# Completion semaphores for the residual-row reloads in the layer tail (x2 loads, adds and stores)

A Trainium2 kernel in raw Bass, reviewed for correctness before it was run.

## The reference

~~~python
import math
import jax
import jax.numpy as jnp
from jax import lax
import numpy as np
D_MODEL = 1024
BATCH = 1
SEQ = 512
DEPTH = 1
DEC_BATCH = 8
DEC_SEQ = 1
PAST_LEN = 4096
PAGE_SIZE = 128
MIX_WIDTH = D_MODEL
ATTN_WIDTH = MIX_WIDTH // 2
CONV_CH = MIX_WIDTH - ATTN_WIDTH
DIFF_HEADS = 4
V_DIM = ATTN_WIDTH // DIFF_HEADS
QK_DIM = V_DIM // 2
QK_COLS = DIFF_HEADS * 2 * QK_DIM
IN_COLS = 2 * QK_COLS + ATTN_WIDTH + 2 * CONV_CH
CONV_K = 31
ROPE_THETA = 10000.0
Q_BLOCK = 128
N_EXPERTS = 32
TOP_K = 4
D_FF = D_MODEL
SWIGLU_LIMIT = 7.0
SWIGLU_ALPHA = 1.702
EPS = 1e-6
NEG = -1e30
kernel_name = "hymba_conformer_diffattn_moe_step"
def _rmsnorm(x, w):
    xf = x.astype(jnp.float32)
    y = xf * lax.rsqrt(jnp.mean(xf * xf, axis=-1, keepdims=True) + EPS)
    return (y * w.astype(jnp.float32)).astype(x.dtype)
def _layernorm(x, g, b):
    xf = x.astype(jnp.float32)
    mu = jnp.mean(xf, axis=-1, keepdims=True)
    xc = xf - mu
    y = xc * lax.rsqrt(jnp.mean(xc * xc, axis=-1, keepdims=True) + EPS)
    return (y * g.astype(jnp.float32) + b.astype(jnp.float32)).astype(x.dtype)
def _rope(x, pos):
    half = QK_DIM // 2
    inv = jnp.power(ROPE_THETA, -jnp.arange(half, dtype=jnp.float32) / half)
    ang = pos[:, None] * inv[None, :]
    cos = jnp.cos(ang)[None, :, None, None, :]
    sin = jnp.sin(ang)[None, :, None, None, :]
    xf = x.astype(jnp.float32)
    x1, x2 = xf[..., :half], xf[..., half:]
    return jnp.concatenate([x1 * cos - x2 * sin, x2 * cos + x1 * sin], axis=-1).astype(x.dtype)
def _project(x, pos, norm1_w, w_in, q_norm_w, k_norm_w):
    B, S, _ = x.shape
    h = _rmsnorm(x, norm1_w)
    p = h @ w_in
    q = p[..., :QK_COLS].reshape(B, S, DIFF_HEADS, 2, QK_DIM)
    k = p[..., QK_COLS:2 * QK_COLS].reshape(B, S, DIFF_HEADS, 2, QK_DIM)
    v = p[..., 2 * QK_COLS:2 * QK_COLS + ATTN_WIDTH].reshape(B, S, DIFF_HEADS, V_DIM)
    ua = p[..., IN_COLS - 2 * CONV_CH:IN_COLS - CONV_CH]
    ub = p[..., IN_COLS - CONV_CH:]
    u = ua * jax.nn.sigmoid(ub)
    q = _rope(_rmsnorm(q, q_norm_w), pos)
    k = _rope(_rmsnorm(k, k_norm_w), pos)
    return q, k, v, u
def _lambda(lq1, lk1, lq2, lk2, lam_init):
    f = jnp.float32
    return (jnp.exp(jnp.sum(lq1.astype(f) * lk1.astype(f)))
            - jnp.exp(jnp.sum(lq2.astype(f) * lk2.astype(f))) + lam_init)
def _scores(q, k):
    s = jnp.einsum('bqhcd,bkhcd->bhcqk', q, k, preferred_element_type=jnp.float32)
    return s * (QK_DIM ** -0.5)
def _diff_weights(s, lam):
    p = jax.nn.softmax(s, axis=-1)
    return p[:, :, 0] - lam * p[:, :, 1]
def _diff_attn_prompt(q, k, v, lam):
    B, S = q.shape[0], q.shape[1]
    nb = S // Q_BLOCK
    qb = jnp.moveaxis(q.reshape(B, nb, Q_BLOCK, DIFF_HEADS, 2, QK_DIM), 1, 0)
    vf = v.astype(jnp.float32)
    kpos = jnp.arange(S)
    def block(args):
        qblk, i = args
        qpos = i * Q_BLOCK + jnp.arange(Q_BLOCK)
        s = jnp.where(kpos[None, :] <= qpos[:, None], _scores(qblk, k), NEG)
        a = _diff_weights(s, lam)
        return jnp.einsum('bhqk,bkhd->bqhd', a, vf)
    o = lax.map(block, (qb, jnp.arange(nb)))
    return jnp.moveaxis(o, 0, 1).reshape(B, S, DIFF_HEADS, V_DIM)
def _diff_attn_sample(q, k_new, v_new, k_past, v_past, lam):
    sq = q.shape[1]
    n_past = k_past.shape[1]
    causal = jnp.arange(sq)[None, :] <= jnp.arange(sq)[:, None]
    s = jnp.concatenate([_scores(q, k_past), jnp.where(causal, _scores(q, k_new), NEG)], axis=-1)
    a = _diff_weights(s, lam)
    o_past = jnp.einsum('bhqk,bkhd->bqhd', a[..., :n_past], v_past.astype(jnp.float32))
    o_new = jnp.einsum('bhqk,bkhd->bqhd', a[..., n_past:], v_new.astype(jnp.float32))
    return o_past + o_new
def _diff_head_out(o, subln_w, lam_init, dtype):
    B, S = o.shape[0], o.shape[1]
    o = _rmsnorm(o, subln_w) * (1.0 - lam_init)
    return o.reshape(B, S, ATTN_WIDTH).astype(dtype)
def _conv_mixer(u_ext, conv_w, conv_b, ln_g, ln_b):
    y = lax.conv_general_dilated(u_ext, conv_w[:, None, :].astype(u_ext.dtype),
                                 window_strides=(1,), padding='VALID',
                                 dimension_numbers=('NWC', 'WIO', 'NWC'),
                                 feature_group_count=CONV_CH)
    y = y + conv_b.astype(y.dtype)
    return jax.nn.silu(_layernorm(y, ln_g, ln_b))
def _moe(h, router_w, router_b, w_gate_up, b_gate_up, w_down, b_down):
    T, D = h.shape
    logits = (h @ router_w).astype(jnp.float32) + router_b.astype(jnp.float32)
    top_vals, top_idx = lax.top_k(logits, TOP_K)
    gates = jax.nn.softmax(top_vals, axis=-1)
    n_assign = T * TOP_K
    blk = max(8, min(256, n_assign // N_EXPERTS))
    n_blocks = -(-n_assign // blk) + N_EXPERTS
    flat_e = top_idx.reshape(-1).astype(jnp.int32)
    order = jnp.argsort(flat_e)
    sorted_e = flat_e[order]
    tok = (order // TOP_K).astype(jnp.int32)
    counts = jnp.bincount(flat_e, length=N_EXPERTS).astype(jnp.int32)
    padded = (counts + blk - 1) // blk * blk
    pad_end = jnp.cumsum(padded)
    pad_start = pad_end - padded
    start = jnp.cumsum(counts) - counts
    dest = pad_start[sorted_e] + jnp.arange(n_assign, dtype=jnp.int32) - start[sorted_e]
    row_tok = jnp.zeros((n_blocks * blk,), jnp.int32).at[dest].set(tok)
    xs = h[row_tok].reshape(n_blocks, blk, D)
    blk_e = jnp.minimum(jnp.searchsorted(pad_end, jnp.arange(n_blocks, dtype=jnp.int32) * blk,
                                         side='right'), N_EXPERTS - 1)
    def expert_block(args):
        xb, e = args
        gu = xb @ w_gate_up[e] + b_gate_up[e]
        g = jnp.minimum(gu[:, :D_FF], SWIGLU_LIMIT)
        u = jnp.clip(gu[:, D_FF:], -SWIGLU_LIMIT, SWIGLU_LIMIT)
        act = (u + 1) * g * jax.nn.sigmoid(SWIGLU_ALPHA * g)
        return act @ w_down[e] + b_down[e]
    ys = lax.map(expert_block, (xs, blk_e)).reshape(n_blocks * blk, D)
    contrib = ys[dest].astype(jnp.float32) * gates.reshape(-1)[order][:, None]
    return jax.ops.segment_sum(contrib, tok, num_segments=T).astype(h.dtype)
def _layer_tail(x, attn, conv, w_out, norm2_w, router_w, router_b, w_gate_up, b_gate_up, w_down, b_down):
    B, S, D = x.shape
    x = x + jnp.concatenate([attn, conv], axis=-1) @ w_out
    h = _rmsnorm(x, norm2_w).reshape(B * S, D)
    return x + _moe(h, router_w, router_b, w_gate_up, b_gate_up, w_down, b_down).reshape(B, S, D)
def setup_inputs(seed: int = 0) -> dict:
    key = jax.random.key(seed)
    it = iter(list(jax.random.split(key, 32)))
    f32 = jnp.float32
    def nrm(shape, scale):
        return scale * jax.random.normal(next(it), shape, f32)
    n_pages = PAST_LEN // PAGE_SIZE
    n_used = DEC_BATCH * n_pages
    n_phys = n_used + max(1, n_used // 4)
    x_prompt = nrm((BATCH, SEQ, D_MODEL), 1.0)
    x_sample = nrm((DEC_BATCH, DEC_SEQ, D_MODEL), 1.0)
    cache_k = nrm((DEPTH, n_phys, PAGE_SIZE, DIFF_HEADS, 2, QK_DIM), 1.0)
    cache_v = nrm((DEPTH, n_phys, PAGE_SIZE, DIFF_HEADS, V_DIM), 1.0)
    state_conv = nrm((DEPTH, DEC_BATCH, CONV_K - 1, CONV_CH), 0.5)
    page_table = jax.random.permutation(next(it), n_phys)[:n_used].reshape(DEC_BATCH, n_pages).astype(jnp.int32)
    return {
        "x_prompt": x_prompt,
        "x_sample": x_sample,
        "cache_k": cache_k,
        "cache_v": cache_v,
        "state_conv": state_conv,
        "page_table": page_table,
        "norm1_w": 1.0 + nrm((DEPTH, D_MODEL), 0.02),
        "w_in": nrm((DEPTH, D_MODEL, IN_COLS), D_MODEL ** -0.5),
        "q_norm_w": 1.0 + nrm((DEPTH, QK_DIM), 0.02),
        "k_norm_w": 1.0 + nrm((DEPTH, QK_DIM), 0.02),
        "lambda_q1": nrm((DEPTH, QK_DIM), 0.1),
        "lambda_k1": nrm((DEPTH, QK_DIM), 0.1),
        "lambda_q2": nrm((DEPTH, QK_DIM), 0.1),
        "lambda_k2": nrm((DEPTH, QK_DIM), 0.1),
        "subln_w": 1.0 + nrm((DEPTH, V_DIM), 0.02),
        "conv_w": nrm((DEPTH, CONV_K, CONV_CH), CONV_K ** -0.5),
        "conv_b": nrm((DEPTH, CONV_CH), 0.01),
        "conv_ln_g": 1.0 + nrm((DEPTH, CONV_CH), 0.02),
        "conv_ln_b": nrm((DEPTH, CONV_CH), 0.01),
        "w_out": nrm((DEPTH, MIX_WIDTH, D_MODEL), MIX_WIDTH ** -0.5),
        "norm2_w": 1.0 + nrm((DEPTH, D_MODEL), 0.02),
        "router_w": nrm((DEPTH, D_MODEL, N_EXPERTS), D_MODEL ** -0.5),
        "router_b": nrm((DEPTH, N_EXPERTS), 0.01),
        "w_gate_up": nrm((DEPTH, N_EXPERTS, D_MODEL, 2 * D_FF), D_MODEL ** -0.5),
        "b_gate_up": nrm((DEPTH, N_EXPERTS, 2 * D_FF), 0.01),
        "w_down": nrm((DEPTH, N_EXPERTS, D_FF, D_MODEL), D_FF ** -0.5),
        "b_down": nrm((DEPTH, N_EXPERTS, D_MODEL), 0.01),
    }
def reference(x_prompt, x_sample, cache_k, cache_v, state_conv, page_table, norm1_w, w_in,
              q_norm_w, k_norm_w, lambda_q1, lambda_k1, lambda_q2, lambda_k2, subln_w,
              conv_w, conv_b, conv_ln_g, conv_ln_b, w_out, norm2_w, router_w, router_b,
              w_gate_up, b_gate_up, w_down, b_down):
    bs, ss = x_sample.shape[0], x_sample.shape[1]
    n_past = page_table.shape[1] * cache_k.shape[2]
    pos_p = jnp.arange(x_prompt.shape[1], dtype=jnp.float32)
    pos_s = n_past + jnp.arange(ss, dtype=jnp.float32)
    xp, xs = x_prompt, x_sample
    kp_l, vp_l, cp_l, ks_l, vs_l, cs_l = [], [], [], [], [], []
    for l in range(DEPTH):
        lam_init = 0.8 - 0.6 * math.exp(-0.3 * l)
        lam = _lambda(lambda_q1[l], lambda_k1[l], lambda_q2[l], lambda_k2[l], lam_init)
        tail = (w_out[l], norm2_w[l], router_w[l], router_b[l], w_gate_up[l], b_gate_up[l], w_down[l], b_down[l])
        conv_p = (conv_w[l], conv_b[l], conv_ln_g[l], conv_ln_b[l])
        q, k, v, u = _project(xp, pos_p, norm1_w[l], w_in[l], q_norm_w[l], k_norm_w[l])
        attn = _diff_head_out(_diff_attn_prompt(q, k, v, lam), subln_w[l], lam_init, xp.dtype)
        u_ext = jnp.pad(u, ((0, 0), (CONV_K - 1, 0), (0, 0)))
        conv = _conv_mixer(u_ext, *conv_p)
        xp = _layer_tail(xp, attn, conv, *tail)
        kp_l.append(k)
        vp_l.append(v)
        cp_l.append(u_ext[:, -(CONV_K - 1):])
        q, k, v, u = _project(xs, pos_s, norm1_w[l], w_in[l], q_norm_w[l], k_norm_w[l])
        k_past = cache_k[l][page_table].reshape(bs, n_past, DIFF_HEADS, 2, QK_DIM)
        v_past = cache_v[l][page_table].reshape(bs, n_past, DIFF_HEADS, V_DIM)
        attn = _diff_head_out(_diff_attn_sample(q, k, v, k_past, v_past, lam), subln_w[l], lam_init, xs.dtype)
        u_ext = jnp.concatenate([state_conv[l].astype(u.dtype), u], axis=1)
        conv = _conv_mixer(u_ext, *conv_p)
        xs = _layer_tail(xs, attn, conv, *tail)
        ks_l.append(k)
        vs_l.append(v)
        cs_l.append(u_ext[:, -(CONV_K - 1):])
    new_k_prompt = jnp.stack(kp_l)
    new_v_prompt = jnp.stack(vp_l)
    new_conv_prompt = jnp.stack(cp_l)
    new_k_sample = jnp.stack(ks_l)
    new_v_sample = jnp.stack(vs_l)
    new_conv_sample = jnp.stack(cs_l)
    return (xp, xs, new_k_prompt, new_v_prompt, new_conv_prompt, new_k_sample, new_v_sample, new_conv_sample)
_drawn_inputs = setup_inputs
def setup_inputs(seed=0):
    import zlib
    import numpy as np
    out = dict(_drawn_inputs(seed))
    spreads = {}
    factors = {'b_gate_up': 8.0, 'b_down': 8.0}
    for name, (base, spread) in spreads.items():
        noise = np.random.default_rng([zlib.crc32(name.encode()), seed]).standard_normal(out[name].shape)
        drawn = base * np.exp(spread * noise) if base else spread * noise
        out[name] = jnp.asarray(drawn.astype(out[name].dtype))
    for name, factor in factors.items():
        out[name] = (out[name] * factor).astype(out[name].dtype)
    return out
~~~

## The kernel before

This version failed with a semaphore race:

~~~text
SemaphoreRace: DVE (I-8657) waits for semaphore $141 xw_loaded >= 16, which can be met by Activation (I-2931) (incremented it to 16) and also by Activation (I-2932) (incremented it to 32): on hardware the wait may pass after either.
~~~

Parts that the change does not touch are left out, as marked.

~~~python
import math
import numpy as np
import concourse.bass as bass
from concourse import mybir
from contextlib import ExitStack
P = 128
D = 1024
KT = D // P
SEQ, NB = 512, 8
TOK = SEQ + NB
TILES = SEQ // P
H, C, QD, VD = 4, 2, 64, 128
HC = H * C
AW = H * VD
CH = 512
CT = CH // P
TAPS = 31
PAGES, PAGE = 32, 128
GP = 2
NG = PAGES // GP
RING = 4
IN_COLS = 2560
E, TOPK, F = 32, 4, 1024
PAIRS = TOK * TOPK
CAP = P
OVF = PAIRS // CAP
BLOCKS = E + OVF
TCOLS = BLOCKS + 1
UNUSED = 1 << 20
LIMIT, ALPHA = 7.0, 1.702
EPS = 1e-6
NEG = -1e30
SM_SCALE = QD ** -0.5
LAM_INIT = 0.8 - 0.6 * math.exp(0.0)
class Chain:
    def __init__(self, eng, sem, base=0):
        self.eng, self.sem, self.base, self.n = eng, sem, base, 0
    def link(self, ins):
        self.n += 1
        ins.then_inc(self.sem, 1)
        self.eng.wait_ge(self.sem, self.base + self.n)
def hybrid_step(nc, x_prompt, x_sample, cache_k, cache_v, state_conv, page_table, norm1_w, w_in,
                q_norm_w, k_norm_w, lambda_q1, lambda_k1, lambda_q2, lambda_k2, subln_w, conv_w,
# ... lines 44 to 48 left out
    ACT = mybir.ActivationFunctionType
    ALU = mybir.AluOpType
    X = mybir.AxisListType.X
    ctx = ExitStack()
    with ctx:
        def sb(name, shape, dt=fp32):
            return ctx.enter_context(nc.sbuf_tensor(name, shape, dt))
        def sem(name):
            return ctx.enter_context(nc.semaphore(name))
        SLOT = 4096
# ... lines 59 to 141 left out
        PS = [ctx.enter_context(nc.psum_tensor(f"bank{i}", [P, 512], fp32)) for i in range(8)]
# ... lines 143 to 169 left out
        TAIL = [1, 2, 3, 4, 0]
        UNITS = H * TILES
        SCHEDULE = []
# ... lines 173 to 202 left out
                plan(("Q", j), 0)
            if j + 1 < UNITS:
                plan(("Q", j + 1), 0)
            if 0 < j <= UNITS:
                plan(("Q", j - 1), 0)
            if j and j % H == 0:
                plan(("N", j // H), 0)
            if j < UNITS:
                plan(("Q", j), 1)
            if j and j % H == 0:
                plan(("N", j // H), 0, 0)
            if j > 1 and (j - 1) % H == 0:
                plan(("N", (j - 1) // H), 1)
        plan(("V", 0), *[1.6] * (CT + 1))
        for n in range(CT + 1):
            plan(("V", 1), 1)
            plan(("L", 0), 0.8)
        plan(("L", 1), 0.7)
        for n in range(4):
            plan(("W", 1), 0.7)
            plan(("L", 1), 0.7)
        for s in range(1, TILES):
            for n in range(4):
                plan(("R", s), 1)
                plan(("W", s + 1), 1)
            plan(("R", s), 1, 1)
        plan(("R", TILES), *[3.5] * 6)
        FINISH = [("O", 0)] + [("L", 2)] * 5 + [("W", 0)] * 4 + [("R", 0)] * 6
        USES = {"P": {1: "TT", 2: "A", 4: "A", 6: "A", 8: "A", 10: "A", 12: "TT", 13: "T"}, "C": {0: "TTTT"},
                "Q": {0: "AA", 3: "T"}, "N": {4: "T"}, "V": {n: "AATT" for n in range(CT)}, "L": {},
                "W": {0: "A", 2: "A"}, "R": {1: "TT", 5: "AA"}, "O": {}}
        bank_use = {"A": {}, "T": {}}
        used, stage_of = {"A": 0, "T": 0}, {}
        for part in [p for p, _w in SCHEDULE] + FINISH:
            n = stage_of.get(part, 0)
            stage_of[part] = n + 1
            for which in "AT":
                bank_use[which].setdefault(part, [])
            for which in ("T" if part == ("P", 0) and n == 13 else "" if part == ("P", 0) and n == 12
                          else USES[part[0]].get(n, "")):
                bank_use[which][part].append(used[which])
                used[which] += 1
        a_no, t_no = bank_use["A"], bank_use["T"]
        def rows_of(s):
            return NB if s == 0 else P
        def tail_no(s):
            return TAIL.index(s)
        x_rows = [x_sample[:, 0, :]] + [x_prompt[0, n * P:(n + 1) * P, :] for n in range(TILES)]
        row0 = [SEQ] + [n * P for n in range(TILES)]
        v_rows = [v_samp[:, :]] + [v_tok[:, n, :] for n in range(TILES)]
        kc = cache_k[0].rearrange("n p h c d -> n p (h c d)")
        vc = cache_v[0].rearrange("n p h d -> n p (h d)")
        new_k_rows = [new_k_s[0, :, 0].rearrange("b h c d -> b (h c d)")] + \
                     [new_k_p[0, 0, n * P:(n + 1) * P].rearrange("b h c d -> b (h c d)") for n in range(TILES)]
        new_v_rows = [new_v_s[0, :, 0].rearrange("b h d -> b (h d)")] + \
                     [new_v_p[0, 0, n * P:(n + 1) * P].rearrange("b h d -> b (h d)") for n in range(TILES)]
        y_out = [y_sample[:, 0, :]] + [y_prompt[0, n * P:(n + 1) * P, :] for n in range(TILES)]
        a_full, a_free = [sem(f"a_full{n}") for n in range(2)], [sem(f"a_free{n}") for n in range(2)]
        t_full, t_free = [sem(f"t_full{n}") for n in range(2)], [sem(f"t_free{n}") for n in range(2)]
        k_full = [sem(f"k_full{n}") for n in range(RING)]
        v_full = [sem(f"v_full{n}") for n in range(RING)]
        win_in = [sem(f"win_in{n}") for n in range(5)]
        w_full = [sem(f"w_full{n}") for n in range(6)]
        w_used = [sem(f"w_used{n}") for n in range(6)]
        y_loaded = [sem(f"y_loaded{n}") for n in range(2)]
        y_stored = [sem(f"y_stored{n}") for n in range(2)]
        (setup_in, x_loaded, norm1_in, wout_in, xw_loaded, norm2_in, sample_rows_out, pages_in,
         lam_in) = [sem(n) for n in ("setup_in", "x_loaded", "norm1_in", "wout_in", "xw_loaded",
                                     "norm2_in", "sample_rows_out", "pages_in", "lam_in")]
        (pool_consts, rstd_done, h_done, qk_copied, v_copied, eb_done, u_done, ss16_done, r16_done, rot_done,
         k_out, v_out, u_out, state_out, conv_done, sample_conv_done, vecs_done) = [sem(n) for n in (
             "pool_consts", "rstd_done", "h_done", "qk_copied", "v_copied", "eb_done", "u_done", "ss16_done",
             "r16_done", "rot_done", "k_out", "v_out", "u_out", "state_out", "conv_done", "sample_conv_done", "vecs_done")]
        (kmul_done, kred_done, pm_done, small_pe, gm_ready, sub_done, exp_done, es_done, pv_done, u_all,
         coef_done, us_done, qb_in, vn_in, sn_in, cmap_done) = [sem(n) for n in (
             "kmul_done", "kred_done", "pm_done", "small_pe", "gm_ready", "sub_done", "exp_done", "es_done",
             "pv_done", "u_all", "coef_done", "us_done", "qb_in", "vn_in", "sn_in", "cmap_done")]
        (max_done, pexp_done, comb_done, o_full, osq_done, oss_done, or_done, on_done) = [sem(n) for n in (
            "max_done", "pexp_done", "comb_done", "o_full", "osq_done", "oss_done", "or_done", "on_done")]
        (mean_done, zc_done, zsq_done, var_done, vr_done, zn_done, ez_done, mix_done, x2_done, h2_out,
         logits_done, logit_read, gexp_done, gexp_ask, gate_done, rank_done, rank_read, gT_done, gT_copied,
         bd_in, rw_in, x2_out) = [sem(n) for n in (
             "mean_done", "zc_done", "zsq_done", "var_done", "vr_done", "zn_done", "ez_done", "mix_done",
             "x2_done", "h2_out", "logits_done", "logit_read", "gexp_done", "gexp_ask", "gate_done",
             "rank_done", "rank_read", "gT_done", "gT_copied", "bd_in", "rw_in", "x2_out")]
        (ot_done, otsq_done, otss_done, otr_done) = [sem(n) for n in ("ot_done", "otsq_done", "otss_done",
                                                                      "otr_done")]
        ex_done = sem("ex_done")
        (taps_done, fold_done, mask_done) = [sem(n) for n in ("taps_done", "fold_done", "mask_done")]
        (counts_done, addr_done, table_zeroed, table_written, table_in, meta_out, meta_in, bias_in,
         bias_split, fill_done, idx_done, gathered, y_scattered, pair_done) = [sem(n) for n in (
             "counts_done", "addr_done", "table_zeroed", "table_written", "table_in", "meta_out", "meta_in",
             "bias_in", "bias_split", "fill_done", "idx_done", "gathered", "y_scattered", "pair_done")]
        (xt_full, xt_copied, gclip_done, sig_done, act_done, at_full, at_copied, y_front, y_back,
         sel_done) = [sem(n) for n in ("xt_full", "xt_copied", "gclip_done", "sig_done",
                                       "act_done", "at_full", "at_copied", "y_front", "y_back", "sel_done")]
        act_step, dve_step, pool_step, dve_loop_step = [sem(n) for n in ("act_step", "dve_step", "pool_step",
                                                                         "dve_loop_step")]
        block = ctx.enter_context(nc.Block())
        def after(eng, s, value):
            if isinstance(value, int) and value <= 0:
                return
            eng.wait_ge(s, value)
        def t_view(bank, n):
            return bank[:, :].rearrange("p (i n) -> p i n", n=P)[:, :, 0:n]
        def h_T_of(part):
            return h_T2 if part[0] == "P" and part[1] % 2 else h_T
        L_COLS = [(0, SEQ // 2), (SEQ // 2, SEQ // 2), (SEQ, NB)]
        l_sq = k_T[:, 2:4, :].rearrange("p a n -> p (a n)").rearrange("p (c n) -> p c n", c=CT)
        x2_of = [x_in, rot, x_in, rot, x_in]
        def pieces(s, dst, k):
            if s:
                return [(dst, A[k % 2][:, :])]
            return [(dst[:, q * P:(q + 1) * P], A[k % 2][32 * q:32 * q + NB, 0:P]) for q in range(4)]
        def filled(full, k):
            return full[k % 2], k // 2 + 1
        V_LAG = 3
        V_START = 5
        V_OF_STEP = {V_START: (), V_START + 1: (0, 1), **{V_START + g: (g,) for g in range(2, NG)}}
        def run_with_samples(step, stages):
            steps = ((b, g) for b in range(-1, NB + 1) for g in range(NG if b < NB else V_START))
            due = 0
            for part, weight in SCHEDULE:
                next(stages[part], None)
                due += weight
                while due >= 1:
                    for b, g in [x for x in [next(steps, None)] if x]:
                        step(b, g)
                    due -= 1
# ... lines 332 to 334 left out
        FOLD, HALF = 4, SEQ // 2
        ROUNDS = (TAPS + 1) // FOLD
        COLS = HALF + FOLD - 1
# ... lines 338 to 342 left out
        CHUNK_SLOT = [2, 3, 4, 5, 0, 1]
# ... lines 344 to 346 left out
        def _(sp):
            sp.dma_start(x_in[0:NB, :], x_rows[0]).then_inc(x_loaded, 16)
            sp.dma_start(norm_b[:, :], norm1_w[0].partition_broadcast(P)).then_inc(norm1_in, 16)
            for c in range(5):
                cols = slice(c * 512, (c + 1) * 512)
                sp.dma_start(w_in_sb[:, :, cols], w_in[0, :, cols].rearrange("(k p) n -> p k n", p=P)
                             ).then_inc(win_in[c], 16)
            sp.wait_ge(pages_in, 16)
            page_regs = [sp.alloc_register(f"page{p}") for p in range(GP)]
            def load_pages(ring, full, cache, used, first_page, r, need):
# ... lines 357 to 393 left out
            for r in range(RING):
                load_k(0, 0, r, True)
            sp.wait_ge(sample_rows_out, 64)
            load_q(0, True)
            load_q(1, False)
# ... lines 399 to 457 left out
            sp.wait_ge(x2_out, 16 * (TILES + 1))
            for u, s in enumerate(TAIL):
                m, b = rows_of(s), u % 2
                if u >= 2:
                    sp.wait_ge(y_stored[b], 16 * (u // 2))
# ... lines 463 to 466 left out
                sp.dma_start(out_rows[b][0:m, TOPK * D:], x2_rows[r:r + m, :]).then_inc(y_loaded[b], 16)
            for u, s in enumerate(TAIL):
                m, b = rows_of(s), u % 2
                sp.wait_ge(y_stored[b], 16 * (u // 2 + 1))
        @block.gpsimd
        def _(pool):
            V = Chain(pool, pool_step)
# ... lines 474 to 513 left out
            pool.wait_ge(addr_done, 1)
            for u, s in enumerate(TAIL):
                m = rows_of(s)
                for kk in range(TOPK):
                    col = u * TOPK + kk
# ... lines 519 to 566 left out
        def _(act):
            V = Chain(act, act_step)
            act.dma_start(pages_sb[:, :], page_table.rearrange("b n -> (b n)").rearrange("(a n) -> a n", a=1)
                          ).then_inc(pages_in, 16)
            for i, vec in enumerate((lambda_q1, lambda_k1, lambda_q2, lambda_k2)):
                act.dma_start(lam4[:, i, :], vec[0].partition_broadcast(P)).then_inc(lam_in, 16)
            n_in = [0]
            def small(dst, src):
                n_in[0] += 16
                act.dma_start(dst, src).then_inc(setup_in, 16)
            small(vecs[0:4, :], conv_b[0].rearrange("(c p) -> c p", p=P))
            small(vecs[4:8, :], conv_ln_g[0].rearrange("(c p) -> c p", p=P))
# ... lines 579 to 608 left out
            def part_p(s):
                n, a_k, t_k = rows_of(s), a_no[("P", s)], t_no[("P", s)]
                act.wait_ge(x_loaded, 16 * (s + 1))
                if s:
                    act.wait_ge(*filled(t_full, t_no[("P", s - 1)][1]))
# ... lines 614 to 616 left out
                if s < TILES:
                    act.dma_start(x_in[:, :], x_rows[s + 1]).then_inc(x_loaded, 16)
                else:
                    act.dma_start(norm_b[:, :], norm2_w[0].partition_broadcast(P)).then_inc(norm2_in, 16)
                if s > 1:
                    act.wait_ge(*filled(a_full, a_no[("P", s - 2)][4]))
# ... lines 623 to 652 left out
                act.wait_ge(rot_done, s + 1)
                act.dma_start(new_k_rows[s], rot[0:n, AW:]).then_inc(k_out if s else sample_rows_out, 16)
                act.wait_ge(*filled(a_free, a_k[2]))
                act.dma_start(new_v_rows[s], v_rows[s]).then_inc(v_out if s else sample_rows_out, 16)
                if s:
                    cols = slice(row0[s], row0[s] + P)
                    copy_t(t_k[2], q_T[:, :, cols], t_view(T[t_k[2] % 2], P))
                    copy_t(t_k[3], k_T[:, :, cols], t_view(T[t_k[3] % 2], P))
                else:
                    act.dma_start(q_rows[:, :], rot[0:n, 0:AW]).then_inc(sample_rows_out, 16)
                    act.wait_ge(kmul_done, 1)
                    act.dma_start(s_new_rows[:, :], snw[0:n, :]).then_inc(sample_rows_out, 16)
                yield
                act.wait_ge(*filled(a_free, a_k[3]))
# ... lines 667 to 673 left out
                else:
                    copy_t(k, sext[:, :, :, TAPS - 1], t_view(T[k % 2], NB))
                    act.wait_ge(sample_rows_out, 64)
                    act.dma_start(s_new[:, :], s_new_rows.rearrange("b n -> (b n)").rearrange(
                        "(a n) -> a n", a=1)).then_inc(sn_in, 16)
# ... lines 679 to 689 left out
                        if ct < CT - 1:
                            V.link(ins)
                    ins.then_inc(t_free[k % 2], 1)
                yield
            def part_v(half):
                cols = slice(half * HALF, (half + 1) * HALF)
                for u in range(CT + 1):
                    n = CT * half + u
                    if u < CT:
                        after(act, fold_done, n - 1)
                        for r, (bank, full, free, k) in enumerate(conv_banks(half, u)):
                            act.wait_ge(*filled(full, k))
                            nc.scalar.activation(part_sums[n % 2][:, r, :], bank[k % 2][:, 0:COLS], ACT.Copy
                                                 ).then_inc(free[k % 2], 1)
                    if u:
                        act.wait_ge(fold_done, n)
                        act.wait_ge(sample_conv_done, 1)
                        nc.scalar.activation(mix_T[:, H + u - 1, cols], M[:, 0:HALF], ACT.Identity,
                                             bias=vec_T[:, u - 1:u]).then_inc(conv_done, 1)
                    yield
            def part_q(j):
                kw = (j // H + 1) * P
                a_k, k = a_no[("Q", j)], t_no[("Q", j)][0]
                if j == 0:
                    act.wait_ge(*filled(a_full, a_no[("P", TILES)][4]))
                    act.dma_start(w_out_sb, w_out[0].rearrange("(k p) n -> p k n", p=P)).then_inc(wout_in, 16)
                yield
                yield
                act.wait_ge(max_done, j + 1)
                if j == 0:
                    act.wait_ge(rot_done, TILES + 1)
                after(act, comb_done, j)
                for c in range(C):
                    b = a_k[c] % 2
                    nc.scalar.activation(exps[c][:, 0:kw], A[b][:, 0:kw], ACT.Exp, bias=stq[:, 2 + c:3 + c],
                                         scale=SM_SCALE, accum_out=stq[:, 4 + c:5 + c]
                                         ).then_inc(a_free[b], 1)
                yield
                after(act, o_full, j)
                copy_t(k, a_T[:, 0:kw], T[k % 2][:, 0:kw])
                yield
                yield
            def part_n(s):
                act.wait_ge(o_full, H * s)
                if s == 1:
                    act.wait_ge(*filled(t_full, t_no[("P", TILES)][1]))
                else:
                    act.wait_ge(*filled(t_full, t_no[("N", s - 1)][0]))
                nc.scalar.activation(o_tok, O[:, :], ACT.Square).then_inc(osq_done, 1)
                yield
                yield
                act.wait_ge(oss_done, s)
                rstd(stq[:, 16:20], stq[:, 12:16], stq[:, 8:12], 1.0 / VD, or_done)
                yield
                yield
                k = t_no[("N", s)][0]
                copy_t(k, mix_T[:, 0:H, row0[s]:row0[s] + P], t_view(T[k % 2], P), scale=sub_w[:, :])
                yield
            def load_x2(u):
                if u > 1:
                    act.wait_ge(x2_out, 16 * (u - 1))
                act.dma_start(x2_of[u][0:rows_of(TAIL[u]), :], x_rows[TAIL[u]]).then_inc(xw_loaded, 16)
            def part_l(g):
                c0, n = L_COLS[g]
                z, sq = mix_T[:, H:2 * H, c0:c0 + n], l_sq[:, :, 0:n]
                if g == 0:
                    act.wait_ge(o_full, UNITS)
                    load_x2(0)
                    load_x2(1)
                    act.dma_start(bd, b_down[0]).then_inc(bd_in, 16)
                    act.dma_start(r_w, router_w[0].rearrange("(k p) n -> p k n", p=P)).then_inc(rw_in, 16)
                yield
                act.wait_ge(zc_done, g + 1)
                after(act, mix_done, g)
                nc.scalar.activation(sq, z, ACT.Square).then_inc(zsq_done, 1)
                yield
                act.wait_ge(var_done, g + 1)
                rstd(qk[:, 256:256 + n], qk[:, 0:n], O[:, 256:256 + n], 1.0 / CH, vr_done)
                yield
                act.wait_ge(zn_done, g + 1)
                for ct in range(CT):
                    nc.scalar.activation(sq[:, ct, :], z[:, ct, :], ACT.Exp, scale=neg_gb[:, ct:ct + 1],
                                         bias=neg_gb[:, CT + ct:CT + ct + 1]).then_inc(ex_done, 1)
                act.wait_ge(ex_done, CT * (g + 1))
                sigmoid_of_exp(sq).then_inc(ez_done, 1)
                yield
                yield
            def part_w(s):
                if tail_no(s) > 1:
                    load_x2(tail_no(s))
                yield from [None] * 4
            def part_r(s):
                u, n, r, a_k = tail_no(s), rows_of(s), row0[s], a_no[("R", s)]
                hn, x2 = TILES + 1 + u, x2_of[u]
                for k in a_no[("W", s)]:
                    act.wait_ge(*filled(a_free, k))
                act.wait_ge(*filled(t_full, t_no[("R", TAIL[u - 1])][1] if u else t_no[("N", TILES)][0]))
                after(act, h2_out, 16 * u)
                normalise(x2, n)
                yield
                act.wait_ge(h_done, hn + 1)
                act.dma_start(h2_rows[r:r + n, :], h_tok[0:n, :]).then_inc(h2_out, 16)
                if u:
                    act.wait_ge(logits_done, u)
                else:
                    act.wait_ge(*filled(a_full, a_no[("P", TILES)][4]))
                copy_h(("R", s), n)
                yield
                yield
                act.wait_ge(gexp_ask, u + 1)
                nc.scalar.activation(str_[0:n, 4:8], top8[0:n, 0:TOPK], ACT.Exp, bias=str_[0:n, 0:1],
                                     accum_out=str_[0:n, 1:2]).then_inc(gexp_done, 1)
                yield
                yield
                for k in a_k:
                    act.wait_ge(*filled(a_free, k))
                act.dma_start(x2_rows[r:r + n, :], x2[0:n, :]).then_inc(x2_out, 16)
                yield
            def sample_step(b, g):
                if 0 <= b < NB and g == 4:
                    act.wait_ge(sub_done, b + 1)
                    after(act, u_all, b)
                    after(act, es_done, b)
# ... lines 813 to 853 left out
            TB = [PS[6], PS[7]]
# ... lines 855 to 865 left out
            for s, n in ((k_out, TILES), (v_out, TILES), (u_out, 2), (state_out, 1)):
                act.wait_ge(s, 16 * n)
            for u, s in enumerate(TAIL):
                m, b = rows_of(s), u % 2
                act.wait_ge(pair_done, TOPK * (u + 1))
                act.dma_start(y_out[s], out_rows[b][0:m, TOPK * D:]).then_inc(y_stored[b], 16)
        @block.tensor
        def _(pe):
# ... lines 874 to 887 left out
            def part_p(s):
                n, a_k, t_k = rows_of(s), a_no[("P", s)], t_no[("P", s)]
                yield
                transpose_h(("P", s), n, s + 1)
# ... lines 892 to 918 left out
            def part_c(_s):
                t_k = t_no[("C", 0)]
                pe.wait_ge(setup_in, 16 * 11)
                fill_t(t_k[0])
                pe.transpose(T[t_k[0] % 2][:, 0:13], vecs[0:13, :], ident[0:13, 0:13]).then_inc(t_full[t_k[0] % 2], 1)
# ... lines 924 to 1029 left out
            def part_w(s):
                u, n, r, a_k = tail_no(s), rows_of(s), row0[s], a_no[("W", s)]
                pe.wait_ge(mix_done, 3 if s == 0 else 1 if s <= 2 else 2)
                if u == 0:
                    pe.wait_ge(wout_in, 16)
                if s:
                    pe.wait_ge(*filled(t_free, t_no[("N", s)][0]))
# ... lines 1037 to 1047 left out
            def part_r(s):
                u, n, a_k, t_k = tail_no(s), rows_of(s), a_no[("R", s)], t_no[("R", s)]
                yield
                transpose_h(("R", s), n, TILES + 2 + u)
# ... lines 1052 to 1137 left out
            TB = [PS[6], PS[7]]
# ... lines 1139 to 1235 left out
        def _(dve):
            V = Chain(dve, dve_step)
# ... lines 1238 to 1241 left out
            def total(out, src):
                return nc.vector.tensor_reduce(out, src, X, ALU.add)
            dve.wait_ge(lam_in, 64)
            pairs = lam4[:, :, :].rearrange("p (a b) n -> p a b n", a=2)
            V.link(mul(pairs[:, :, 0, :], pairs[:, :, 0, :], pairs[:, :, 1, :]))
# ... lines 1247 to 1257 left out
            nc.vector.scalar_tensor_tensor(cmap[:, 0, :], cmap[:, 1, :], nlam[:, :], cmap[:, 0, :],
                                           ALU.mult, ALU.add).then_inc(cmap_done, 1)
            dve.wait_ge(norm1_in, 16)
            def scale_rows(done, src, n):
                dve.wait_ge(rstd_done, done)
                nc.vector.scalar_tensor_tensor(h_tok[0:n, :], src[0:n, :], stn[0:n, 2:3], norm_b[0:n, :],
                                               ALU.mult, ALU.mult).then_inc(h_done, 1)
            def part_p(s):
                n, a_k, t_k = rows_of(s), a_no[("P", s)], t_no[("P", s)]
                qk3 = qk[0:n, :].rearrange("p (g d) -> p g d", d=QD)
                rot3 = rot[0:n, :].rearrange("p (g d) -> p g d", d=QD)
# ... lines 1269 to 1276 left out
                if s == 1:
                    dve.wait_ge(sample_rows_out, 64)
                if s > 1:
                    dve.wait_ge(k_out, 16 * (s - 1))
# ... lines 1281 to 1285 left out
                if s == 0:
                    dve.wait_ge(setup_in, 16 * 11)
                for i in range(2):
                    V.link(mul(cw[0:n, i, :].rearrange("p (a n) -> p a n", n=32),
# ... lines 1290 to 1338 left out
                for c in range(C):
                    k = a_no[("Q", j)][c]
                    dve.wait_ge(*filled(a_full, k))
                    V.link(nc.vector.reduce_max(stq[:, c:c + 1], A[k % 2][:, 0:kw], X))
                nc.vector.tensor_scalar(stq[:, 2:4], stq[:, 0:2], -SM_SCALE, None, ALU.mult).then_inc(max_done, 1)
                yield
                yield
                for k in a_no[("Q", j)]:
                    dve.wait_ge(*filled(a_free, k))
                V.link(nc.vector.reciprocal(stq[:, 6:8], stq[:, 4:6]))
                V.link(mul(stq[:, 7:8], stq[:, 7:8], nlam[:, :]))
                if j:
                    dve.wait_ge(*filled(t_full, t_no[("Q", j - 1)][0]))
                else:
                    dve.wait_ge(k_out, 16 * TILES)
                    for k in t_no[("P", TILES)][2:4]:
                        dve.wait_ge(*filled(t_full, k))
                V.link(nc.vector.tensor_scalar(a_tok[:, 0:kw], exps[0][:, 0:kw], stq[:, 6:7], None, ALU.mult))
                nc.vector.scalar_tensor_tensor(a_tok[:, 0:kw], exps[1][:, 0:kw], stq[:, 7:8], a_tok[:, 0:kw],
                                               ALU.mult, ALU.add).then_inc(comb_done, 1)
                yield
                yield
            def part_n(s):
                yield
                dve.wait_ge(osq_done, s)
                total(stq[:, 8:12], o_tok.rearrange("p (h n) -> p h n", h=H)).then_inc(oss_done, 1)
                yield
                yield
                dve.wait_ge(or_done, s)
                mul(o_tok.rearrange("p (h n) -> p h n", h=H), O[:, :].rearrange("p (h n) -> p h n", h=H),
                    stq[:, 16:20].unsqueeze(2).to_broadcast([P, H, VD])).then_inc(on_done, 1)
                yield
                yield
            def part_v(half):
                yield from [None] * (CT + 1)
            def part_l(g):
                c0, n = L_COLS[g]
                z, sq = mix_T[:, H:2 * H, c0:c0 + n], l_sq[:, :, 0:n]
                dve.wait_ge(mean_done, g + 1)
                nc.vector.scalar_tensor_tensor(z, O[:, 0:n].unsqueeze(1).to_broadcast([P, CT, n]), -1.0 / CH, z,
                                               ALU.mult, ALU.add).then_inc(zc_done, 1)
                yield
                yield
                dve.wait_ge(vr_done, g + 1)
                mul(z, z, qk[:, 256:256 + n].unsqueeze(1).to_broadcast([P, CT, n])).then_inc(zn_done, 1)
                yield
                dve.wait_ge(ex_done, CT * (g + 1))
                for ct in range(CT):
                    V.link(nc.vector.tensor_scalar(z[:, ct, :], z[:, ct, :], vec_T[:, 4 + ct:5 + ct],
                                                   vec_T[:, 8 + ct:9 + ct], ALU.mult, ALU.add))
                yield
                dve.wait_ge(ez_done, g + 1)
                mul(z, z, sq).then_inc(mix_done, 1)
                yield
            def part_w(s):
                u, n, a_k, x2 = tail_no(s), rows_of(s), a_no[("W", s)], x2_of[tail_no(s)]
                for c in range(2):
                    yield
                    k = a_k[c]
                    dve.wait_ge(*filled(a_full, k))
                    if c == 0:
                        dve.wait_ge(xw_loaded, 16 * (u + 1))
                    cols = slice(c * 512, (c + 1) * 512)
                    add(x2[0:n, cols], x2[0:n, cols], A[k % 2][0:n, :]).then_inc(a_free[k % 2], 1)
                    yield
            def part_r(s):
                u, n, a_k, x2 = tail_no(s), rows_of(s), a_no[("R", s)], x2_of[tail_no(s)]
                if u == 0:
                    dve.wait_ge(norm2_in, 16)
                    V.link(nc.vector.memset(onehot[:, :, :, :], 0.0))
                    V.link(nc.vector.memset(rankk[:, :, :], 0.0))
                scale_rows(TILES + 2 + u, x2, n)
                yield
                yield
                dve.wait_ge(logits_done, u + 1)
                add(logit[0:n, :], M[0:n, 256:256 + E], r_b[0:n, :]).then_inc(logit_read, 1)
                dve.wait_ge(logit_read, u + 1)
                V.link(nc.vector.max(top8[0:n, :], logit[0:n, :]))
                V.link(nc.vector.max_index(idx8[0:n, :], top8[0:n, :], logit[0:n, :]))
                V.link(nc.vector.tensor_copy(idxf[0:n, :], idx8[0:n, :]))
                nc.vector.tensor_scalar(str_[0:n, 0:1], top8[0:n, 0:1], -1.0, None, ALU.mult).then_inc(gexp_ask, 1)
                yield
                dve.wait_ge(gexp_done, u + 1)
                V.link(nc.vector.reciprocal(str_[0:n, 2:3], str_[0:n, 1:2]))
                V.link(nc.vector.tensor_scalar(gates[0:n, u, :], str_[0:n, 4:8], str_[0:n, 2:3], None, ALU.mult))
                for k in range(TOPK):
                    V.link(nc.vector.tensor_scalar(onehot[0:n, u, k, :], iota_e[0:n, :], idxf[0:n, k:k + 1], None,
                                                   ALU.is_equal))
                V.link(total(chosen[0:n, u, :], onehot[0:n, u, :, :].rearrange("p k e -> p e k")))
                V.link(mul(gtmp[0:n, :, :], onehot[0:n, u, :, :],
                           gates[0:n, u, :].unsqueeze(2).to_broadcast([n, TOPK, E])))
                total(gsum[0:n, :], gtmp[0:n, :, :].rearrange("p k e -> p e k")).then_inc(gate_done, 1)
                yield
                dve.wait_ge(rank_done, u + 1)
                dve.wait_ge(gate_done, u + 1)
                dve.wait_ge(gT_done, u + 1)
                V.link(mul(gtmp[0:n, :, :], onehot[0:n, u, :, :],
                           M[0:n, 288:288 + E].unsqueeze(1).to_broadcast([n, TOPK, E])))
                V.link(total(rankk[0:n, u, :], gtmp[0:n, :, :]))
                nc.vector.tensor_copy(g_T[:, 0:n], M[0:E, 320:320 + n]).then_inc(gT_copied, 1)
                yield
                for c in range(2):
                    k = a_k[c]
                    dve.wait_ge(*filled(a_full, k))
                    cols = slice(c * 512, (c + 1) * 512)
                    add(x2[0:n, cols], x2[0:n, cols], A[k % 2][0:n, :]).then_inc(a_free[k % 2], 1)
                yield
            def sample_step(b, g):
                kb = b + 1
                if kb < NB:
                    r = g % RING
                    if g == 0:
                        dve.wait_ge(qb_in, 32 if kb == 0 else 16 * (kb + 1))
                        if kb == 0:
                            dve.wait_ge(sn_in, 16)
                        V.link(nc.vector.tensor_copy(sc[0:1, kb % 2, PAGES, :], s_new[0:1, kb * HC:(kb + 1) * HC]))
                    dve.wait_ge(k_full[r], 16 * GP * (4 * kb + g // RING + 1))
                    V.link(mul(k_ring[:, r, :, :], k_ring[:, r, :, :],
                               q_b[:, kb % 2, :].unsqueeze(1).to_broadcast([P, GP, AW])))
                    total(sc[:, kb % 2, GP * g:GP * (g + 1), :],
                          k_ring[:, r, :, :].rearrange("p g (h d) -> p g h d", d=QD)).then_inc(kred_done, 1)
                    if g == NG - 1:
                        dve.wait_ge(kred_done, NG * (kb + 1))
# ... lines 1462 to 1562 left out
            STEPS = 7
# ... lines 1564 to 1615 left out
            copy_y(n + (E - 1), False)
            for u, s in enumerate(TAIL):
                m, b = rows_of(s), u % 2
                dve.wait_ge(y_loaded[b], 32 * (u // 2 + 1))
                acc = out_rows[b][0:m, TOPK * D:]
# ... lines 1621 to 1624 left out
_INS = ["x_prompt", "x_sample", "cache_k", "cache_v", "state_conv", "page_table", "norm1_w", "w_in", "q_norm_w",
        "k_norm_w", "lambda_q1", "lambda_k1", "lambda_q2", "lambda_k2", "subln_w", "conv_w", "conv_b", "conv_ln_g",
        "conv_ln_b", "w_out", "norm2_w", "router_w", "router_b", "w_gate_up", "b_gate_up", "w_down", "b_down"]
_OUTS = [(1, 512, 1024), (8, 1, 1024), (1, 1, 512, 4, 2, 64), (1, 1, 512, 4, 128), (1, 1, 30, 512),
# ... lines 1629 to 1635 left out
def kernel(**inputs):
# ... lines 1637 to 1642 left out
    for name in _INS:
        a = _np.ascontiguousarray(inputs[name])
        arrays[f"in_{name}"] = a
        args.append(nc.dram_tensor(f"in_{name}", a.shape, _mybir.dt.from_np(a.dtype), kind="ExternalInput").ap())
# ... lines 1647 to 1649 left out
    args.append(nc.dram_tensor("rope_table", table.shape, fp32, kind="ExternalInput").ap())
    for i, shape in enumerate(_OUTS):
        args.append(nc.dram_tensor(f"out_{i}", shape, fp32, kind="ExternalOutput").ap())
    for name, shape, dt in (("h2_rows", (TOK, D), fp32), ("x2_rows", (TOK, D), fp32), ("y_rows", (PAIRS, D), fp32),
                            ("q_rows", (NB, AW), fp32), ("s_new_rows", (NB, HC), fp32),
                            ("slot_table", (P * TCOLS, 1), i32)):
        args.append(nc.dram_tensor(name, shape, dt, kind="Internal").ap())
# ... lines 1657 to 1660 left out
~~~

## The change

The tail of the layer reloads the residual rows x for five row groups into two alternating SBUF buffers, `x_in` and `rot`, and VectorE adds the output projection to them. Two of these loads are issued back to back on the Activation queue and used to share one completion semaphore. The change gives each buffer its own semaphore, `xw_loaded[u % 2]`, and makes the VectorE wait count only the loads into that buffer. Each wait then names the one load it depends on, while the early prefetch of the second row group is kept.

~~~diff
--- before.py
+++ after.py
@@ -260,15 +260,16 @@
         a_full, a_free = [sem(f"a_full{n}") for n in range(2)], [sem(f"a_free{n}") for n in range(2)]
         t_full, t_free = [sem(f"t_full{n}") for n in range(2)], [sem(f"t_free{n}") for n in range(2)]
         k_full = [sem(f"k_full{n}") for n in range(RING)]
         v_full = [sem(f"v_full{n}") for n in range(RING)]
+        xw_loaded = [sem(f"xw_loaded{n}") for n in range(2)]
         win_in = [sem(f"win_in{n}") for n in range(5)]
         w_full = [sem(f"w_full{n}") for n in range(6)]
         w_used = [sem(f"w_used{n}") for n in range(6)]
         y_loaded = [sem(f"y_loaded{n}") for n in range(2)]
         y_stored = [sem(f"y_stored{n}") for n in range(2)]
-        (setup_in, x_loaded, norm1_in, wout_in, xw_loaded, norm2_in, sample_rows_out, pages_in,
-         lam_in) = [sem(n) for n in ("setup_in", "x_loaded", "norm1_in", "wout_in", "xw_loaded",
+        (setup_in, x_loaded, norm1_in, wout_in, norm2_in, sample_rows_out, pages_in,
+         lam_in) = [sem(n) for n in ("setup_in", "x_loaded", "norm1_in", "wout_in",
                                      "norm2_in", "sample_rows_out", "pages_in", "lam_in")]
         (pool_consts, rstd_done, h_done, qk_copied, v_copied, eb_done, u_done, ss16_done, r16_done, rot_done,
          k_out, v_out, u_out, state_out, conv_done, sample_conv_done, vecs_done) = [sem(n) for n in (
              "pool_consts", "rstd_done", "h_done", "qk_copied", "v_copied", "eb_done", "u_done", "ss16_done",
@@ -747,9 +748,9 @@
                 yield
             def load_x2(u):
                 if u > 1:
                     act.wait_ge(x2_out, 16 * (u - 1))
-                act.dma_start(x2_of[u][0:rows_of(TAIL[u]), :], x_rows[TAIL[u]]).then_inc(xw_loaded, 16)
+                act.dma_start(x2_of[u][0:rows_of(TAIL[u]), :], x_rows[TAIL[u]]).then_inc(xw_loaded[u % 2], 16)
             def part_l(g):
                 c0, n = L_COLS[g]
                 z, sq = mix_T[:, H:2 * H, c0:c0 + n], l_sq[:, :, 0:n]
                 if g == 0:
@@ -1396,9 +1397,9 @@
                     yield
                     k = a_k[c]
                     dve.wait_ge(*filled(a_full, k))
                     if c == 0:
-                        dve.wait_ge(xw_loaded, 16 * (u + 1))
+                        dve.wait_ge(xw_loaded[u % 2], 16 * (u // 2 + 1))
                     cols = slice(c * 512, (c + 1) * 512)
                     add(x2[0:n, cols], x2[0:n, cols], A[k % 2][0:n, :]).then_inc(a_free[k % 2], 1)
                     yield
             def part_r(s):
~~~

## The check

The check is the build for the chip, then a run in the instruction-level simulator with its race detector on. The run must end, and the outputs must be finite and agree with the reference within bounds. The ways it can end:

A. it passes
B. a data race: two accesses to the same memory (SBUF, PSUM or DRAM) that nothing orders, a PSUM bank conflict among them
C. a semaphore race: a wait that different increments can meet, or an increment or clear that is not ordered with a wait and can change what the wait sees
D. deadlock or hang: instructions wait on each other for ever, whether the build finds the cycle, the simulator stops, or the run times out
E. NaN or inf turns up in an output or on the way
F. wrong values: finite, but they differ from the reference by more than the check allows
G. a read of memory that was never written or still holds another tile's data, or an access out of bounds
H. the build refuses the kernel: no space, an operand or instruction that the hardware rules do not allow, or a check of the builder such as low-precision accumulation
I. the chip stops the program with an error

## The review, before the run

**The new pair `xw_loaded[0..1]`.**
- Loads u = 0, 2, 4 raise semaphore 0 to 16, 32, 48. Loads u = 1, 3 raise semaphore 1 to 16, 32.
- The wait `16 * (u // 2 + 1)` asks for 16, 16, 32, 32, 48, so the counts match.
- A second load on the same semaphore must not be in flight when VectorE waits for the first, unless it was held back until the first was complete. Load 2 follows `act.wait_ge(x2_out, 16)`. Store 0 is issued only after the `a_free` waits on the R(1) adds, and those follow the DVE wait for load 0.
- Load 3 is behind store 1 in the same way. Load 4 comes after store 2 in Activation program order, hence after the DVE wait for load 2. The reported race on `xw_loaded` is closed.

**Semaphore budget.** The change adds one semaphore. The old one was $141 and was the 42nd in the visible allocation order. The visible list ends about 103 later, near $244, so the last becomes about $245. That fits in 256.

**Other uses of the name.** The old scalar is gone from both the tuple and the list of names, which stay in step. The load and the wait are the only visible users, and both now index it.

**First fills of the two buffers.**
- `x_in` and `rot` are refilled only after `act.wait_ge(o_full, UNITS)`.
- The last `rot` store to `new_k_rows` is covered by the DVE wait `k_out, 16 * TILES` in Q(0), which precedes that.

**`h2_out`.** Activation waits for `16 * u` before `h_tok` is rewritten, and exactly u stores have been issued then. Each wait asks for the full total, so it is unambiguous.

**`x2_out`, the other semaphore of the same loop.** All five stores `act.dma_start(x2_rows[r:r + n, :], ...)` raise this one semaphore. `load_x2(u)` waits for `16 * (u - 1)`. The question is how many stores have been issued at each of these waits, with `TAIL = [1, 2, 3, 4, 0]`.
- Load 2 is in the first stage of W(3), beside the first stage of R(2). Only store 0, from R(1), has been issued. The wait for 16 equals the total, so it is safe.
- Load 3 is in the first stage of W(4), beside the first stage of R(3). Stores 0 and 1 have been issued. The wait for 32 equals the total, so it is safe.
- Load 4 is in W(0), which is in `FINISH`. `SCHEDULE` ends with `plan(("R", TILES), *[3.5] * 6)`. All six stages of R(4) therefore precede W(0), and the sixth issues store 3.
- So four stores have been issued when Activation executes `wait_ge(x2_out, 48)`, and the total can reach 64. Load 3 proved only that stores 0 and 1 were complete.

Nothing visible makes store 3 follow the completion of store 2. Activation waits on `h2_out`, `a_free` and `gexp_ask` in between, and none of these carries the completion of store 2. The only later wait is SP's, for the full 80.

Sharing the Activation queue does not help. The Trainium skill's "DMA: Bandwidth & Descriptors" says completion is not FIFO per issuing engine, and that two in-flight DMAs on one semaphore can fill each other's count.

The wait for 48 can thus be met by store 2 or by store 3. The hazard is real: store 2 reads `x_in`, and load 4 overwrites `x_in`. The shape matches the earlier report: two DMAs from one Activation queue, one semaphore, and a wait for the lower count. That report concerned a DVE wait in W(1), which executes earlier, so it could have hidden this one. The detector should object at the wait, before load 4 can be reported as a data race.

**Numerics, shapes and uninitialised reads.** The change alters none of them. The expert stage behind the tail is mostly left out and cannot be cleared here, but it comes later than W(0).

**Least trusted place:** `act.wait_ge(x2_out, 16 * (u - 1))` at u = 4. It would need a semaphore per buffer as well, or a wait for 64.

Chances: A 0.12, B 0.04, C 0.76, D 0.02, E 0.01, F 0.02, G 0.01, H 0.01, I 0.01.

Forecast: C

## The result

The version failed with a semaphore race.

~~~text
SemaphoreRace: Activation (I-3125) waits for semaphore $209 x2_out >= 48, which can be met by Activation (I-3082) (incremented it to 48) and also by Activation (I-3103) (incremented it to 64): on hardware the wait may pass after either.
~~~

## The repair

A later version passed the same check. Against the failing version:

~~~diff
--- before.py
+++ after.py
@@ -742,19 +742,19 @@
                 act.wait_ge(oss_done, s)
                 rstd(stq[:, 16:20], stq[:, 12:16], stq[:, 8:12], 1.0 / VD, or_done)
                 yield
                 yield
                 k = t_no[("N", s)][0]
                 copy_t(k, mix_T[:, 0:H, row0[s]:row0[s] + P], t_view(T[k % 2], P), scale=sub_w[:, :])
                 yield
             def load_x2(u):
                 if u > 1:
-                    act.wait_ge(x2_out, 16 * (u - 1))
+                    act.wait_ge(x2_out, 16 * (TILES if u == TILES else u - 1))
                 act.dma_start(x2_of[u][0:rows_of(TAIL[u]), :], x_rows[TAIL[u]]).then_inc(xw_loaded[u % 2], 16)
             def part_l(g):
                 c0, n = L_COLS[g]
                 z, sq = mix_T[:, H:2 * H, c0:c0 + n], l_sq[:, :, 0:n]
                 if g == 0:
                     act.wait_ge(o_full, UNITS)
                     load_x2(0)
                     load_x2(1)
                     act.dma_start(bd, b_down[0]).then_inc(bd_in, 16)
~~~

## Why

**The lines.** Every store of a finished row group raises one semaphore: `act.dma_start(x2_rows[r:r + n, :], x2[0:n, :]).then_inc(x2_out, 16)`. The reload of a buffer waits on it with `act.wait_ge(x2_out, 16 * (u - 1))` in `load_x2`. A wait on a shared DMA semaphore does not name one set of finished transfers when a later transfer on that semaphore can raise it before the counted ones are complete. At u = 4 a later one can.

**The count.** The order is `TAIL = [1, 2, 3, 4, 0]`, and the store sits in the sixth stage of Activation's `part_r`.
- For u = 2, `load_x2` runs in the first stage of W(3), just after the first stage of R(2). Only the store of R(1) has been issued. The total is 16 and the wait asks for 16.
- For u = 3, it runs in the first stage of W(4), after the first stage of R(3). Two stores have been issued. The total is 32 and the wait asks for 32.
- For u = 4, it runs in the first stage of W(0), which is in `FINISH`. The schedule before it ends with `plan(("R", TILES), *[3.5] * 6)`, so all six stages of R(4) have run. Four stores have been issued. The total is 64, but the wait asks for 16 * 3 = 48.

The pattern holds while R and W are interleaved. It breaks where R(4) runs to its end before W(0) starts.

**The message.** A wait of 48 on `x2_out` occurs only at u = 4, so I-3125 is that wait. The increment to 48 (I-3082) is the third store, R(3), u = 2. The increment to 64 (I-3103) is the fourth, R(4), u = 3. Activation issues both, but no wait between them covers completion of the third store. The wait of load 3 covers only the first two. Either store could therefore supply the last part of 48.

**What is at stake.** With `x2_of = [x_in, rot, x_in, rot, x_in]`, the third store reads `x_in`, and load 4 then overwrites the first 8 rows of `x_in`. The wait exists to keep the two apart.

**What the change did.** Its diff leaves the `x2_out` lines alone, so this fault was already in the earlier version. That version stopped at the DVE wait on `xw_loaded`. Splitting `xw_loaded` by buffer removed that report: the new run stops elsewhere, and the later version passes with the split in place.

**The repair.** It changes one line, to `act.wait_ge(x2_out, 16 * (TILES if u == TILES else u - 1))`. At u = 4 the wait is now 64, the full total of the four stores issued, so it can be met only when all of them are complete, the third included. The waits at u = 2 and u = 3 keep their values.

This is a cure. Load 4 now really follows the store it must follow. It also waits for the store from `rot`, which it does not need. It cannot block itself, since all four stores come earlier in Activation's program order. The repair shown has no other line, and that version passed.

A separate `x2_out` per buffer, with the wait in `load_x2` counting that buffer's stores and the SP wait for `16 * (TILES + 1)` split to match, would also make the counts exact. Not run.

**Not settled.** The bodies of `plan` and `normalise` are left out. The stage order is read from the calls and agrees with the totals 48 and 64 in the message. No run shows wrong data from this fault.

## On a chip

It could do harm on a chip, though no chip run is shown. The Trainium skill's "DMA: Bandwidth & Descriptors" says that DMAs from one issuing engine need not complete in order and that two in flight on one semaphore can fill each other's count. Load 4 could then overwrite the first 8 rows of `x_in` while the third store still reads them, spoiling rows 256 to 263 of `x2_rows` by the code; a whole R(4) lies between, so how often it would happen is not known.

## The review in hindsight

The review was right, down to the wait and the two stores. The deciding step was to leave the renamed semaphore and count stores issued against the value asked for at each `load_x2`: "four stores have been issued when Activation executes `wait_ge(x2_out, 48)`, and the total can reach 64". Reading the end of `SCHEDULE` together with `FINISH` showed that u = 4 differs from u = 2 and u = 3. The second remedy it named, "a wait for 64", is the repair.

Its semaphore budget also holds. By the same visible count `x2_out` comes out at $209, as the message prints.

One small flaw lies in the closing argument. "Activation waits on `h2_out`, `a_free` and `gexp_ask` in between" leaves out others, among them `h_done`, `logits_done` and `t_full`, which R(4) also waits on, and the waits of any sample steps run between its stages. None of those printed carries the completion of the third store either, so the conclusion stands, but the list should have been complete before saying that nothing orders the two.

## What to carry to other kernels

When several DMAs raise one semaphore, count at each wait how many can have been issued by then. If the wait asks for less than that total, and nothing holds the later DMA back until the earlier ones are complete, it does not name a particular transfer, even when one engine issued them all. Count every trip, above all the last, where a software-pipelined schedule stops interleaving and one more transfer may already be out. After repairing such a race on one semaphore, count the other semaphores of the same loop, because the checker's first report can hide the next.
